# A change to a kernel

A Trainium2 kernel in raw Bass. Each change is traced through the code before it is run; then its result is given, and at the end why.

## The inputs

From the reference program:

~~~python
D_MODEL = 1024
BATCH = 1
SEQ = 256
DEPTH = 2
CHUNK = 64
N_MIXERS = 2
N_LAYERS_A = (DEPTH + N_MIXERS - 1) // N_MIXERS
N_LAYERS_B = DEPTH // N_MIXERS
CONV_A_WIDTH = 31
CONV_B_WIDTH = 3
N_GROUPS = 4
EXPERTS_PER_GROUP = 8
N_EXPERTS = N_GROUPS * EXPERTS_PER_GROUP
TOP_K = 2
D_EXPERT = D_MODEL // 2
ROUTE_BLOCK = 128
ALPHA = (2.0 * DEPTH) ** 0.25
BETA = (8.0 * DEPTH) ** -0.25
LN_EPS = 1e-5
HEAD_DIM = 64
ROPE_THETA = 10000.0
A_HEADS = 8
A_CONFIGS = ((128, 1), (512, 4), (2048, 16))
B_HEADS = 8
B_KV_HEADS = 2
B_WINDOW = 128
C_HEADS = 8
IDX_HEADS = 8
IDX_DIM = 64
TOPK_MAX = 256
QUERY_BLOCK = 128
BAND_BLOCK = 128
D_FF = 2816
DN_ALPHA = (2 * DEPTH) ** 0.25
DN_BETA = (8 * DEPTH) ** -0.25
A_W = A_HEADS * HEAD_DIM
B_QW = B_HEADS * HEAD_DIM
B_KW = B_KV_HEADS * HEAD_DIM
C_W = C_HEADS * HEAD_DIM
D_IN = sum(IN_SIZES)
_drawn_inputs = setup_inputs
def setup_inputs(seed=0):
    out = dict(first_inputs(seed))
    for name, value in second_inputs(seed + 1).items():
        if name != "x":
            out[name + "_2"] = value
    return out
def setup_inputs(seed=0):
    import zlib
    import numpy as np
    out = dict(_drawn_inputs(seed))
    spreads = {}
    factors = {'a_b_in': 6.142,
     'a_b_dw': 4.054,
     'a_ln_g': 15.743,
     'a_ln_b': 15.8,
     'a_b_out': 8.837,
     'r_b_group': 11.284,
     'r_b_expert': 7.376,
     'sink_b_2': 23.839,
     'mix_ln_b': 2.694,
     'ffn_ln_g': 2.783,
     'ffn_ln_b': 2.968}
    for name, (base, spread) in spreads.items():
        noise = np.random.default_rng([zlib.crc32(name.encode()), seed]).standard_normal(out[name].shape)
        drawn = base * np.exp(spread * noise) if base else spread * noise
        out[name] = __import__('jax').numpy.asarray(drawn.astype(out[name].dtype))
    for name, factor in factors.items():
        out[name] = (out[name] * factor).astype(out[name].dtype)
    return out
~~~

## The kernel

This version passes the check below. Parts that the changes do not touch are left out, as marked.

~~~python
from collections import namedtuple
from contextlib import ExitStack
import numpy as np
import concourse.bass as bass
from concourse import mybir
F32 = mybir.dt.float32
F32R = mybir.dt.float32r
U32 = mybir.dt.uint32
I32 = mybir.dt.int32
ALU = mybir.AluOpType
ACT = mybir.ActivationFunctionType
AX = mybir.AxisListType.X
P = 128
T = 256
D = 1024
KC = 8
# ... lines 17 to 27 left out
AREA = 13312
# ... lines 29 to 36 stand in the diff
CAP = 64
# ... lines 38 to 112 left out
    def mark(self, name, *label, by=1):
        if name not in self.sems:
            self.sems[name] = self.make(name)
        assert self.owner.setdefault(name, self.now) == self.now, (name, label)
        self.count[name] = self.count.get(name, 0) + by
        if self.blank:
            self.value[name, label] = self.count[name]
        assert self.value[name, label] >= self.count[name], (name, label)
        return self.sems[name], by
    def at(self, name, *label):
        if self.blank and (name, label) not in self.value:
            return None, 1
        assert self.value[name, label] > 0
        return self.sems[name], self.value[name, label]
# ... lines 127 to 201 left out
def program(nc, I, out):
    with ExitStack() as ctx:
        def sb(name, shape, dt=F32):
            return ctx.enter_context(nc.sbuf_tensor(name, shape, dt))
        sig = Signals(lambda name: ctx.enter_context(nc.semaphore(name)))
        mark, at = sig.mark, sig.at
# ... lines 208 to 240 left out
        YB = [ctx.enter_context(nc.psum_tensor(f"y{i}", [P, 512], F32)) for i in range(4)]
        WB = [ctx.enter_context(nc.psum_tensor(f"w{i}", [P, 512], F32)) for i in range(4)]
# ... lines 243 to 245 left out
        ca = small[:, 8:16]
# ... lines 247 to 266 left out
        cact = area(10496, KC, 32)
# ... lines 268 to 277 left out
        lg = area(0, 2, 40)
# ... lines 279 to 350 left out
        def want_ada(l, cb, kc):
            wanted.append(("ada", l, cb, kc))
# ... lines 353 to 371 left out
        def want_hybrid(key, l):
# ... lines 373 to 377 left out
            for step in projs:
# ... lines 379 to 385 left out
                elif step[0] == "dup":
                    name, i = step[1]
                    c0, wide, _ = small_at[name]
                    want_unit((key, "w", c0), W[:, c0:c0 + wide], KC, wide,
                              lambda w, i=i: w[:, :, 64 * i:64 * i + 64].unsqueeze(2).to_broadcast([P, KC, 2, 64]),
# ... lines 391 to 408 left out
        for kc in range(KC):
            want_ada(0, 0, kc)
        want_stage("a")
        for f in range(KC):
            want_pair(f, 0)
            want_pair(f, 1)
# ... lines 415 to 426 stand in the diff
            j, q = divmod(f, 2)
# ... lines 428 to 433 stand in the diff
        want_experts(1)
# ... lines 435 to 439 left out
        piece_of, unit_list = {}, [w for w in wanted if w[0] == "unit"]
# ... lines 441 to 446 left out
        def load_units(upto, seen):
            for i in range(len(units), min([upto] + [x for x in fenced if x > seen] + [len(unit_list)])):
                _, key, src, k, n, cut, shape = unit_list[i]
                parts, view = block(src, k, n) if k else (src, lambda r: r)
                if key not in piece_of:
                    piece_of[key] = len(pieces)
                    pieces.append({"parts": parts, "units": []})
                pieces[piece_of[key]]["units"].append(i)
                units.append(Unit(piece_of[key], lambda r, cut=cut, view=view: cut(view(r)), shape))
        n_seen = 0
        for w in wanted:
# ... lines 458 to 462 left out
            elif w[0] == "ada":
                _, l, cb, kc = w
                piece_of[w] = len(pieces)
                pieces.append({"parts": [(lambda r: r, I["ada_w"][l, kc * P:(kc + 1) * P, cb * 2048:(cb + 1) * 2048])],
                               "units": []})
            elif w[0] == "up":
# ... lines 469 to 474 left out
                piece_of[w] = len(pieces)
# ... lines 476 to 478 left out
            elif w[0] == "down":
# ... lines 480 to 484 left out
                piece_of[w] = len(pieces)
                pieces.append({"parts": [(lambda r: r, src.rearrange("(p k) n -> p (k n)", p=P))], "units": []})
        assert len(units) == len(unit_list)
        def in_ring(key):
            return ring[:, piece_of[key] % NSLOT, :]
# ... lines 490 to 499 left out
        norms = ["mix0", "ffn0", "mix1", "ffn1"] + [f"n{l}{j}" for l in range(DEPTH) for j in range(3)]
        y_of = {"mix0": "a_out", "ffn0": ("moe", 0), "mix1": "b_out", "ffn1": ("moe", 1)}
# ... lines 502 to 513 left out
        for l in range(DEPTH):
# ... lines 515 to 523 stand in the diff
        def low_done(i):
# ... lines 525 to 527 left out
        def turned_at(n, t, f):
            if n == "ffn0":
                return WB[2 * t + f // 4][:, f % 4 * P:f % 4 * P + P]
            if t == 0:
                return YB[f // 4][:, f % 4 * P:f % 4 * P + P]
            spare = WB[2:4] if n in ("n00", "n10") else WB[1:3]
            return [YB[2], spare[0], YB[3], spare[1]][f // 2][:, f % 2 * P:f % 2 * P + P]
# ... lines 535 to 544 left out
        def a_pair(f):
            return (YB[3][:, 0:T], YB[1][:, 0:T]) if f == 0 else (WB[f % 2][:, 0:T], WB[f % 2][:, T:2 * T])
# ... lines 547 to 551 left out
        def down_read(l, e_):
            return at("ring_read", piece_of["down", l, e_, 1]) if e_ else at("ring_read", "early", l)
# ... lines 554 to 559 left out
        def sync_engine(sp):
            def late(l):
                sp.wait_ge(*at("late_blocks", l))
                any_ = sp.value_load(blk_n[0:1, 0:1], min_val=0, max_val=1)
                with sp.If(any_ != 0):
                    sp.drain().then_inc(late_all[l], 1)
                    sp.wait_ge(late_all[l], 5)
                    with sp.Fori(0, 3) as r:
                        with sp.Fori(0, E) as x:
                            here = sp.value_load(blk_n[0:1, bass.ds(r * E + x + 1, 1)], min_val=0, max_val=1)
                            with sp.If(here != 0):
                                for h in range(2):
                                    for u, nm in enumerate(("e_w_gate", "e_w_up")):
# ... lines 573 to 596 left out
            for n, piece in enumerate(pieces):
                if n in ln_before:
                    name = ln_before[n]
                    before = norms.index(name) - 1
# ... lines 601 to 607 stand in the diff
                    sp.dma_start(rb[:, :, :].rearrange("o l n -> o (l n)"), I["router_b"]).then_inc(*mark("in_more", 0, by=16))
                    sp.dma_start(wr[:, :, :, :].rearrange("p l k n -> p (l k n)"), I["routers"]).then_inc(*mark("in_more", 0, by=16))
                    sp.dma_start(sinkr[:, :], I["sink_b_2"].rearrange("l h -> (l h)").unsqueeze(0).to_broadcast([P, 16])).then_inc(
# ... lines 611 to 613 left out
                if n >= NSLOT:
# ... lines 615 to 617 left out
                    else:
                        sp.wait_ge(*at("ring_read", pieces[n - NSLOT].get("read", n - NSLOT)))
                for view, src in piece["parts"]:
                    sp.dma_start(view(ring[:, n % NSLOT, :]), src).then_inc(*mark(f"ring{n % NSLOT}", n, by=16))
                for l in range(DEPTH):
                    if n == piece_of["down", l, E - 1, 1] and not sig.blank:
# ... lines 624 to 630 left out
        def tensor_engine(pe):
            def ada(l, cb, kc):
                n = piece_of["ada", l, cb, kc]
# ... lines 634 to 643 stand in the diff
                                    start=kc == 0, stop=kc == KC - 1)
# ... lines 645 to 656 stand in the diff
            def spread(l, which, banks):
                pe.wait_ge(*at("ada_col", l, 1 + which))
                for h in range(2):
                    for q in range(4):
                        c = 8 * (GM if which == 0 else GF) + 4 * h + q
                        ins = pe.matmul(banks[h][:, q * P:(q + 1) * P], mcol[:, l, c:c + 1].to_broadcast([P, P]), ident, start=True, stop=True)
# ... lines 663 to 671 left out
            def router_shift(l):
                pe.wait_ge(*at("route_v", "router", l))
# ... lines 674 to 682 left out
            def router(l, n):
                for t in range(2):
                    for h in range(2):
                        pe.wait_ge(*at("norm_v", n, "scale", t, h))
# ... lines 687 to 692 left out
                    o = YB[1 + t][:, 0:40]
                    for kc in range(KC):
                        if kc % 4 == 0:
                            pe.wait_ge(*at("route_v" if (t, kc) == (1, 4) else "route_s", "n_t", l, t, kc // 4))
# ... lines 697 to 781 left out
            def out_rows(key, between=lambda k: None):
                i0 = first[key]
                for k in range(KC - 3):
                    pe.wait_ge(*low_done(i0 + k))
                    pe.wait_ge(*at("z_hi", key, k))
                    pe.wait_ge(*at("z_lo", key, k))
                    row(k, KC, i0 + k, *z_tiles(key, k))
                    between(k)
                last_rows(key, KC, i0 + KC - 3, lambda k: z_tiles(key, k))
            def mixer_a():
# ... lines 792 to 818 left out
                for f in range(KC):
                    if f >= 2:
                        pe.wait_ge(*at("a_u", f - 2))
                    if f == 0:
                        first_two_x(i0)
                    else:
                        proj(a_pair(f)[0], i0 + 2 * f)
                        proj(a_pair(f)[1], i0 + 2 * f + 1)
                    if f == 5:
                        ada_turn(0, 1)
                    if f == 7:
                        ada_turn(0, 2)
                    for s in range(ADA_AT[f], ADA_AT[f + 1]):
                        ada(*ADA_ORDER[s // 8], s % 8)
# ... lines 833 to 864 stand in the diff
                    b = WB[2 * f % 4]
                    if f >= 2:
                        pe.wait_ge(*at("b_u", f - 2))
                    if f == 0:
                        pe.wait_ge(*at("x_part", 0, 1))
                        first_two([YB[0][:, 0:T], YB[1][:, 0:T]], i0, "ffn0")
# ... lines 871 to 873 left out
                    b = WB[2 * f % 4 + 1]
# ... lines 875 to 891 stand in the diff
                pe.matmul(b[:, 32:64], ones[:, :], oo[:, 0, :], start=True, stop=False)
                pe.matmul(b[:, 32:64], tri, oo[:, 1, :], start=False, stop=True)
                pe.matmul(b[:, 64:96], ones[:, :], oo[:, 0, :], start=True, stop=False)
# ... lines 895 to 901 stand in the diff
                    i = banks[0] % 4
# ... lines 903 to 907 left out
                def gather_half(part, q):
# ... lines 909 to 911 left out
                    for k in range(2):
                        kc = 2 * q + k
                        for t in range(2):
                            for j, a in enumerate((vh, vl)):
                                if part == 0 and kc == 0:
                                    pe.wait_ge(*at("route_s" if j == 0 else "route_v", "v_hi" if j == 0 else "v_lo", l, t))
# ... lines 918 to 920 left out
                def gather(g, kc):
# ... lines 922 to 925 left out
                    for t in range(2):
                        for j, a in enumerate((vh, vl)):
# ... lines 928 to 930 left out
                def up(e_):
# ... lines 932 to 939 left out
                    for h in range(2):
# ... lines 941 to 943 left out
                        else:
                            for v in range(2):
                                np_ = piece_of["up", l, e_, 2 * h + v]
# ... lines 947 to 994 left out
                def combine(p):
# ... lines 996 to 998 left out
                    for t in range(2):
                        for dh in range(2):
                            for j, a in enumerate((yh, yl)):
                                ins = pe.matmul(YB[2 * t + dh][:, :], ct[:, i, t * P:(t + 1) * P], a[:, i, dh, :],
                                                start=p == 0 and j == 0, stop=p == E // 2 - 1 and j == 1)
                        ins.then_inc(*mark("combined", l, p, t))
                def add_residual():
                    pe.wait_ge(*at("x_new", n, 1))
                    for t in range(2):
                        for h in range(2):
                            pe.matmul(YB[2 * t + h][:, :], ident, xa[:, t, h * 512:(h + 1) * 512], start=False, stop=False)
                def spread_norm(name, v, h):
                    b = bank("ln_scaled", name, v, h)
                    for q in range(4):
                        ins = pe.matmul(b[:, q * P:(q + 1) * P], col(name[0:3] + ("_ln_g", "_ln_b")[v], 8 * l + 4 * h + q).to_broadcast([P, P]),
                                        ident, start=True, stop=True)
                    ins.then_inc(*mark("scale_rows", name, v, h))
                def spread_scale(h):
                    b = bank("row_made", h)
                    pe.wait_ge(*at("fold_b", 0))
                    for q in range(4):
                        c = 4 * h + q
                        ins = pe.matmul(b[:, q * P:(q + 1) * P], ab_b[:, 0, c:c + 1].to_broadcast([P, P]), ident, start=True, stop=True)
# ... lines 1022 to 1024 left out
                for e_ in range(E + 3):
# ... lines 1026 to 1038 stand in the diff
                    if e_ < E:
# ... lines 1040 to 1052 left out
            def late(l):
# ... lines 1054 to 1056 left out
                with pe.If(any_ != 0):
                    pe.drain().then_inc(late_all[l], 1)
                    pe.wait_ge(late_all[l], 5)
                    with pe.Fori(0, 3) as r:
                        with pe.Fori(0, E) as x:
                            here = pe.value_load(blk_n[0:1, bass.ds(r * E + x + 1, 1)], min_val=0, max_val=1)
                            with pe.If(here != 0):
# ... lines 1064 to 1092 left out
                                for t in range(2):
                                    for dh in range(2):
                                        pe.matmul(YB[2 * t + dh][:, :], ct_late[0:64, t * P:(t + 1) * P], ye[0:64, 0, dh, :], start=False,
# ... lines 1096 to 1119 left out
            def hybrid(key, l, n):
# ... lines 1121 to 1140 left out
                for s in steps:
# ... lines 1142 to 1174 left out
                    elif s[0] == "index":
# ... lines 1176 to 1184 left out
                        pe.matmul(YB[h % 4][:, 128:384], q[:, 128:256], k[:, 0:256], start=True, stop=True).then_inc(
# ... lines 1186 to 1225 left out
                    elif s[0] == "scores":
# ... lines 1227 to 1236 left out
                        for q in range(2):
                            p = 64 * q
                            b = YB[2 * (c % 2) + q]
# ... lines 1240 to 1275 left out
                out_rows((key, "out"))
            pe.wait_ge(*at("in_const", 0))
            for kc in range(NSLOT):
                ada(0, 0, kc)
            to_feature_x()
            for kc in range(NSLOT, KC):
                ada(0, 0, kc)
            ada_turn(0, 0)
            pe.wait_ge(*at("ones", 0))
# ... lines 1285 to 1293 stand in the diff
            router_shift(1)
# ... lines 1295 to 1306 left out
        def weight_highs(ac, upto):
            while made["s"] < upto:
# ... lines 1309 to 1312 left out
                for l, fence in enumerate(fences):
# ... lines 1314 to 1327 left out
        def vector_engine(ve):
            def ada_col(l, cb):
                ve.wait_ge(*at("ada_turned", l, cb))
                src = ada_cols(l, cb)[:, :].rearrange("p (j g r) -> p j g r", j=4, g=4)[:, :, :, 0]
                dst = mcol[:, l, cb * 16:(cb + 1) * 16].rearrange("p (g j) -> p j g", g=4)
                ve.tensor_tensor(dst, src, colr("ada_b", 48 * l + 16 * cb, 16).rearrange("p (g j) -> p j g", g=4), ALU.add).then_inc(
                    *mark("ada_col", l, cb))
            def spread(l, which, banks):
                for h in range(2):
                    ve.wait_ge(*at("gate_rows", l, which, h))
                    bank = YB[2 + h] if (l, which) == (1, 0) else WB[banks[h]]
                    ve.tensor_scalar(gb[:, h * 512:(h + 1) * 512], bank[:, :], 1.0, None, ALU.add).then_inc(
                        *mark("gate_wide", l, which, h))
            def fold_x():
                ve.wait_ge(*at("ada_col", 0, 0))
                ve.tensor_scalar(ab[:, 0, :], mvec(0, SCM), 1.0, None, ALU.add).then_inc(*mark("ab", "x", 0))
                ve.tensor_copy(ab[:, 1, :], mvec(0, SHM)).then_inc(*mark("ab", "x", 1))
            def fold_mix(l):
                if l == 0:
                    ve.wait_ge(*at("in_more", 0))
                    ve.wait_ge(*at("aff_s", 3))
                    ve.wait_ge(*at("aff_v", 2, 1))
                else:
                    ve.wait_ge(*at("xg_s", 0, 3, 6))
                    ve.wait_ge(*at("xg_v", 0, 3, 7))
                ve.wait_ge(*at("ada_col", l, 2))
                ve.wait_ge(*at("ada_col", l, 1))
                g, b = colr("mix_ln_g", 8 * l, 8), colr("mix_ln_b", 8 * l, 8)
                ve.tensor_scalar(ab[:, 2, :], mvec(l, SCF), 1.0, None, ALU.add).then_inc(*mark("ab", l, 2))
                ve.wait_ge(*at("ab", l, 2))
                ve.tensor_tensor(ab[:, 0, :], ab[:, 2, :], g, ALU.mult).then_inc(*mark("ab", l, 0))
                ve.tensor_tensor(ab[:, 3, :], ab[:, 2, :], b, ALU.mult).then_inc(*mark("ab", l, 3))
                ve.wait_ge(*at("ab", l, 3))
                ve.tensor_tensor(ab[:, 1, :], ab[:, 3, :], mvec(l, SHF), ALU.add).then_inc(*mark("ab", l, 1))
                ve.wait_ge(*at("ab", l, 0))
                ve.tensor_tensor(wr_n, wr[:, l, :, :], ab[:, 0, :].unsqueeze(2).to_broadcast([P, KC, 40]), ALU.mult).then_inc(
                    *mark("route_v", "router", l))
# ... lines 1365 to 1388 left out
            def norm(n, gate):
# ... lines 1390 to 1392 left out
                def half(t, h):
# ... lines 1394 to 1407 left out
                    if gate is not None:
                        ve.scalar_tensor_tensor(v, y[:, :], gate / ALPHA, xs, ALU.mult, ALU.add).then_inc(*mark("norm_v", n, "gated", t, h))
                        ve.wait_ge(*at("norm_v", n, "gated", t, h))
                    else:
                        ve.tensor_tensor(v, y[:, :], gb[:, h * 512:(h + 1) * 512], ALU.mult).then_inc(
                            *mark("norm_v", n, "gated", t, h))
                        ve.wait_ge(*at("norm_v", n, "gated", t, h))
                        ve.tensor_tensor(v, v, xs, ALU.add).then_inc(*mark("norm_v", n, "added", t, h))
                        ve.wait_ge(*at("norm_v", n, "added", t, h))
                    ve.bn_stats(st[:, t, h, :], v).then_inc(*mark("norm_v", n, "stats", t, h))
                for t in range(2):
# ... lines 1419 to 1430 left out
                    else:
                        ve.wait_ge(*at("rstd", n, t))
                        ve.wait_ge(*at("norm_v", n, "mean", t))
# ... lines 1434 to 1437 left out
            def stats(n, t, eps):
                ve.wait_ge(*at("norm_v", n, "stats", t, 1))
                ve.bn_aggr(mv[:, t, :], st[:, t, :, :].rearrange("p a b -> p (a b)")).then_inc(*mark("norm_v", n, "mean", t))
                ve.wait_ge(*at("norm_v", n, "mean", t))
# ... lines 1442 to 1453 left out
            def norm_moe(l, nxt):
                n = f"ffn{l}"
                weight_lows(ve, first[nxt] + 1)
                for t in range(2):
                    ve.wait_ge(*at("combined", l, E // 2 - 1, t))
                    for h in range(2):
                        ve.bn_stats(st[:, t, h, :], YB[2 * t + h][:, :]).then_inc(*mark("norm_v", n, "stats", t, h))
# ... lines 1461 to 1471 left out
            def x_part(t):
                for h in range(2):
# ... lines 1474 to 1476 left out
                    ve.scalar_tensor_tensor(xa[:, t, part], YB[2 * t + h][:, :], mv[:, t, 0:1], lnp[:, 0, part], ALU.subtract,
# ... lines 1478 to 1491 left out
            def last_unit(key):
                return first[key] + KC - 1 if key in ("a_out", "b_out") or key[1] == "out" else first[key] + 65
            def mixer_a():
                todo = []
                def add_tap(j, f):
                    if j == 0:
                        ve.wait_ge(*at("a_u", f))
# ... lines 1499 to 1507 left out
                for f in range(KC):
                    weight_lows(ve, i0 + 2 * f + 4)
                    ve.wait_ge(*at("a_sig", f))
                    ve.scalar_tensor_tensor(uA[:, f, 30:30 + T], a_pair(f)[0], col("a_b_in", f), tmpA[:, f % 4, :], ALU.add,
                                            ALU.mult).then_inc(*mark("a_u", f))
                    if f == 6:
                        ada_col(0, 1)
                    if f < CONV_V:
                        todo.extend((j, f) for j in range(CW))
                    if f == KC - 1:
                        ve.wait_ge(*at("a_u", f))
# ... lines 1519 to 1525 left out
                    del todo[:8]
# ... lines 1527 to 1533 stand in the diff
                        *mark("a_mid", f))
# ... lines 1535 to 1540 left out
                for k in range(KC):
                    weight_lows(ve, first["a_out"] + min(k + AHEAD + 1, KC))
# ... lines 1543 to 1552 left out
                            ve.tensor_tensor(xa[:, t, :], xa[:, t, :], bias_gated, ALU.add).then_inc(*mark("bias_v", 1 + t))
# ... lines 1554 to 1560 stand in the diff
                ve.tensor_copy(ang, posi).then_inc(*mark("angle", 0))
# ... lines 1562 to 1568 left out
                for i, cst in enumerate(split_const(TWO_PI, 4, 10)):
# ... lines 1570 to 1576 left out
                ve.wait_ge(*at("angle", 9))
# ... lines 1578 to 1583 stand in the diff
                    ve.tensor_tensor(uB[:, f, 2:2 + T], WB[2 * f % 4][:, T:2 * T] if f else YB[1][:, 0:T], tmpB[:, f % 4, :],
                                     ALU.mult).then_inc(*mark("b_u", f))
                    if f in (1, 2):
                        for h in range(2):
# ... lines 1588 to 1594 stand in the diff
                    ve.tensor_scalar(zB[:, f, :], uB[:, f, 0:T], col("b_w_dw", f), None, ALU.mult).then_inc(*mark("b_conv", f, 0))
# ... lines 1596 to 1601 left out
                    ve.wait_ge(*at("b_gate", f))
# ... lines 1603 to 1608 stand in the diff
                        ve.wait_ge(*at("route_v", l, *prior[0]))
                    prior[0] = label
                    make().then_inc(*mark("route_v", l, *label))
                prior = [None]
                t_tok = [None, None]
                def both(name, make, after=None):
                    for t in range(2):
                        if t_tok[t] is not None:
                            ve.wait_ge(*at("route_v", l, *t_tok[t]))
                        if after is not None:
                            ve.wait_ge(*at("route_s", l, after, t))
                        t_tok[t] = (name, t)
                        make(t).then_inc(*mark("route_v", l, name, t))
# ... lines 1622 to 1627 left out
                ve.wait_ge(*at("w_used", first["a_out" if l == 0 else "b_out"] + KC - 1))
                for t in range(2):
                    if t:
                        ve.wait_ge(*at("route_pe", "turned", l, 1, 1))
                        ve.tensor_copy(n_t[:, 1, 4:8, :].rearrange("p f n -> p (f n)"), WB[3][:, :]).then_inc(
                            *mark("route_v", "n_t", l, 1, 1))
                    ve.wait_ge(*at("route_s", "v_hi", l, t))
                    ve.tensor_tensor(in_chunks(vl[:, t, :]), by_four(vv[:, t, :]), in_chunks(vh[:, t, :].bitcast(F32)), ALU.subtract).then_inc(*mark("route_v", "v_lo", l, t))
                for t in range(2):
                    ve.wait_ge(*at("route_pe", "logits", l, t))
                    ve.tensor_copy(lg[:, t, :], YB[1 + t][:, 0:40]).then_inc(*mark("route_v", l, "lg"))
                t_tok[0] = t_tok[1] = ("lg",)
                both("gmax", lambda t: ve.max(m8[:, t, 0, :], lg[:, t, 0:8]))
                both("gidx", lambda t: ve.max_index(ix[:, t, 0, :], m8[:, t, 0, :], lg[:, t, 0:8]))
# ... lines 1642 to 1644 left out
                both("lgp", lambda t: ve.tensor_tensor(lg[:, t, 8:40], lg[:, t, 8:40], pen[:, t, :], ALU.add))
                both("emax", lambda t: ve.max(m8[:, t, 1, :], lg[:, t, 8:40]))
                both("eidx", lambda t: ve.max_index(ix[:, t, 1, :], m8[:, t, 1, :], lg[:, t, 8:40]))
# ... lines 1648 to 1661 left out
                ve.wait_ge(*at("route_v", l, "cnt"))
                for t in range(2):
                    for j in range(2):
                        i = 2 * t + j
                        ve.tensor_tensor_reduce(jk[:, i, :], oh_[:, t, j, :], cum[:, t, :], 1.0, 0.0, ALU.mult, ALU.add,
                                                rk[:, i:i + 1]).then_inc(*mark("route_v", l, "rk", i))
# ... lines 1668 to 1672 left out
                def choose_half(part):
                    cols = slice(T * part, T * part + T)
                    ve.wait_ge(*at("route_v", l, "sg0"))
# ... lines 1676 to 1682 left out
                def choose(g):
# ... lines 1684 to 1690 left out
                    ve.wait_ge(*at("route_v", l, "sg3"))
# ... lines 1692 to 1714 left out
                def many_tokens():
# ... lines 1716 to 1724 left out
                    ve.wait_ge(*at("route_v", l, "most"))
# ... lines 1726 to 1734 left out
                def gathered(g, kc):
                    u = g % 2
                    ve.wait_ge(*at("gathered", l, g, kc))
                    if g >= 2 and kc == 1:
                        ve.wait_ge(*at("ring_read", piece_of["up", l, 8 * (g - 2) + 7, 3]))
# ... lines 1740 to 1752 left out
                for e_ in range(E + 3):
                    if e_ < E:
                        i = e_ % 2
                        ve.wait_ge(*at("silu", l, e_))
                        b = bank_of(("up", e_))
# ... lines 1758 to 1772 left out
                    if e_ < E:
# ... lines 1774 to 1779 left out
                        ve.tensor_tensor(he[:, i, :, :, :].rearrange("p c h s -> p (c h) s"), b[:, 0:T].rearrange("p (a s) -> p a s", a=4),
                                         wrow[:, e_ // 2 % 2, 64 * i:64 * i + 64].unsqueeze(1).to_broadcast([P, 4, CAP]),
# ... lines 1782 to 1787 left out
                    if e_ < E:
# ... lines 1789 to 1800 left out
                            weigh(1, e_ - 2)
# ... lines 1802 to 1808 stand in the diff
                            h = e_ - 25
                            ve.wait_ge(*at("scale_rows", h))
                            ve.wait_ge(*at("ring_read", piece_of["up", 0, 23, 3]))
# ... lines 1812 to 1814 left out
            def fold_b():
                ve.wait_ge(*at("ada_col", 1, 0))
# ... lines 1817 to 2047 left out
            ve.tensor_copy(cact, ca.unsqueeze(2).to_broadcast([P, KC, 32])).then_inc(*mark("act_c", 0))
# ... lines 2049 to 2051 left out
            for a in range(8):
                ve.tensor_tensor(cw4[a], const[:, C_SAME:C_SAME + 32].unsqueeze(1).to_broadcast([P, GROUPS, 32]),
                                 dw4[:, a, :].unsqueeze(2).to_broadcast([P, GROUPS, 32]), ALU.mult).then_inc(*mark("cw4", a))
# ... lines 2055 to 2099 left out
        def scalar_engine(ac):
# ... lines 2101 to 2126 left out
            def ada_row(l, cb):
                ac.wait_ge(*at("ring_read", piece_of["ada", l, cb, KC - 1]))
                if (l, cb) != (0, 0):
                    ac.wait_ge(*at("ada_turned", *((l, cb - 1) if cb else (0, 2))))
                ac.copy(mrow, ada_sum(l, cb)[:, :]).then_inc(*mark("ada_row", l, cb))
            def mixer_a():
                i0 = first["a"]
                def shift(f):
                    n = f - CONV_V
                    ac.wait_ge(*at("a_u", f))
# ... lines 2137 to 2148 left out
                for f in range(KC):
                    weight_highs(ac, i0 + 2 * f + 4)
                    if f >= 4:
                        ac.wait_ge(*at("a_u", f - 4))
# ... lines 2153 to 2155 left out
                    if f == 1:
                        ac.activation(xa[:, :, :], xa[:, :, :], ACT.Copy, scale=ALPHA).then_inc(*mark("x_scaled", 0))
                        ac.dma_start(const[:, NFIRST:], I["consts"][:, NFIRST:]).then_inc(*mark("in_rest", 0, by=16))
                    if f == 4:
                        ada_row(0, 1)
                    if f == 6:
                        ada_row(0, 2)
                    if CONV_V <= f < KC - 1:
                        shift(f)
                    if f == KC - 1:
                        ac.wait_ge(*at("a_u", f))
# ... lines 2167 to 2170 left out
                        ins.then_inc(*mark("shifted_s", 0))
# ... lines 2172 to 2178 stand in the diff
                    ac.wait_ge(*at("a_mid", f))
                    if f == 0:
# ... lines 2181 to 2187 stand in the diff
                        *mark("a_z", f))
                    z_high("a_out", f, hh[:, f, :], sqA[:, f, :], "a_z", f)
                    if f >= 2:
                        weight_highs(ac, first["a_out"] + f + 1)
            def weight_out(key):
                for k in range(KC):
                    weight_highs(ac, first[key] + min(k + AHEAD + 1, KC))
# ... lines 2195 to 2200 stand in the diff
                    ac.wait_ge(*at("w_used", i0 + 3 * f + 1))
                    ac.copy(tmpB[:, f % 4, :], (WB[2 * f % 4] if f else YB[0])[:, 0:T]).then_inc(*mark("b_raw", f))
# ... lines 2203 to 2211 left out
            def moe(l, n):
# ... lines 2213 to 2222 left out
                def gathered(g, kc):
                    u = g % 2
                    ac.wait_ge(*at("gathered", l, g, kc))
                    if g >= 2 and kc == 0:
                        ac.wait_ge(*at("ring_read", piece_of["up", l, 8 * (g - 2) + 7, 3]))
# ... lines 2228 to 2238 left out
                for t in range(2):
# ... lines 2240 to 2243 left out
                    ac.wait_ge(*at("norm_v", n, "scale", t, 1))
                    ac.copy(in_chunks(vh[:, t, :]), by_four(vv[:, t, :])).then_inc(*mark("route_s", "v_hi", l, t))
                for t in range(2):
                    ac.wait_ge(*at("route_v", l, "gneg", t))
                    ac.activation(ef[:, t, 0:4], lg[:, t, 0:4], ACT.Exp, bias=sc[:, t, 7:8], accum_out=sc[:, t, 1:2]).then_inc(
                        *mark("route_s", l, "gsum", t))
                for t in range(2):
                    ac.wait_ge(*at("route_v", l, "eneg", t))
                    ac.activation(sc[:, t, 3:4], m8[:, t, 1, 1:2], ACT.Exp, bias=sc[:, t, 0:1]).then_inc(*mark("route_s", l, "e2", t))
# ... lines 2253 to 2259 stand in the diff
                        ac.wait_ge(*at("ring_read", piece_of["up", l, e_, 3]))
                        if e_ >= 2:
                            ac.wait_ge(*at("hd_turned", l, e_ - 2))
                        ac.activation(hd[:, i, :].rearrange("p (c q) -> p q c", c=2), by_two(bank_of(("up", e_))[:, 0:T]), ACT.Silu).then_inc(*mark("silu", l, e_))
# ... lines 2264 to 2316 left out
            def hybrid(key, l):
# ... lines 2318 to 2324 left out
                for s in steps:
# ... lines 2326 to 2361 left out
                    elif s[0] == "index":
# ... lines 2363 to 2366 left out
                        ac.activation(sm[:, h % 2, :], YB[h % 4][:, 0:384], ACT.Relu).then_inc(*mark("idx_relu", key, h))
# ... lines 2368 to 2400 left out
            ac.dma_start(posi, I["positions_2"].to_broadcast([P, T])).then_inc(*mark("in_pos", 0, by=16))
            ac.wait_ge(*at("in_vecs", 0))
            ac.activation(ca, colr("c", 0, 8), ACT.Silu).then_inc(*mark("silu_c", 0))
# ... lines 2404 to 2431 left out
        def pool_engine(po):
# ... lines 2433 to 2436 left out
            def new_x(n):
                for t in range(2):
                    po.wait_ge(*at("norm_v", n, "scale", t, 1))
# ... lines 2440 to 2447 left out
            def mixer_a():
                def shift(f):
                    n = f - CONV_V
                    po.wait_ge(*at("a_u", f))
# ... lines 2452 to 2460 left out
                po.dma_start(bias_rows, I["a_b_out"].to_broadcast([P, D])).then_inc(*mark("in_bias", 0, by=16))
# ... lines 2462 to 2464 left out
                po.tensor_tensor(rsd, var, nhalf.to_broadcast([P, 2]), ALU.pow).then_inc(*mark("a_rsd", 0))
# ... lines 2466 to 2549 left out
        late_pe, late_ve, late_ac, late_dma, late_in, late_step = [
            ctx.enter_context(nc.semaphore("late_" + name)) for name in ("pe", "ve", "ac", "dma", "in", "step")]
# ... lines 2552 to 2605 left out
~~~

## The check

Each version is built for the chip and then run in the instruction-level simulator with its race detector on. The run must end, and the outputs must be finite and agree with the reference within bounds. A version can fail by a data race, a semaphore race, a deadlock, NaN or inf, wrong values, a read of memory that it has not written, or a refusal by the build. The simulator fills memory that was never written with NaN and refuses most reads of bytes that still belong to an earlier tile.

## Change 1, to the kernel above

~~~diff
--- before.py
+++ after.py
@@ -29,8 +29,8 @@
 UNITS = 3
 AHEAD = 2
 SEG = ((0, 128), (128, 384))
-ADA_ORDER = ((0, 1), (0, 2), (1, 0))
-ADA_AT = (0, 2, 4, 6, 8, 12, 16, 20, 24)
+ADA_ORDER = ((0, 1), (0, 2))
+ADA_AT = (0, 2, 4, 6, 8, 10, 12, 14, 16)
 C_ID, C_INV, C_SAME, C_PERM, C_MA, C_MB, C_MC, C_IO, C_IG, C_TRI, C_I5 = 0, 128, 129, 161, 289, 673, 1057, 1441, 1473, 1505, 1633
 NFIRST = 161
 NCONST = 2145
@@ -415,12 +415,12 @@
             for s in range(ADA_AT[f], ADA_AT[f + 1]):
                 want_ada(*ADA_ORDER[s // 8], s % 8)
         for kc in range(KC):
-            want_ada(1, 1, kc)
+            want_ada(1, 0, kc)
         want_stage("a_out")
         for k in range(KC):
             want_row("a_out", I["a_w_out"][0], k)
         for kc in range(KC):
-            want_ada(1, 2, kc)
+            want_ada(1, 1, kc)
         want_experts(0)
         want_stage("b")
         for f in range(KC):
@@ -428,6 +428,9 @@
             want_cols("b_in", I["b_w_in"][0], D + 256 * j, q)
             want_cols("b_in", I["b_w_in"][0], 2 * D + 256 * j, q)
             want_cols("b_in", I["b_w_in"][0], 256 * j, q)
+            if 1 <= f < 5:
+                for kc in range(2 * f - 2, 2 * f):
+                    want_ada(1, 2, kc)
         want_stage("b_out")
         for k in range(KC):
             want_row("b_out", I["b_w_out"][0], k)
@@ -515,9 +518,9 @@
             for j in range(3):
                 h_bias[f"n{l}{j}"] = colr("ln_b_2", 8 * (3 * l + j), 8)
         def ada_sum(l, cb):
-            return YB[2] if (l, cb) in ((0, 2), (1, 1)) else YB[0]
+            return YB[2] if (l, cb) in ((0, 2), (1, 0)) else YB[0]
         def ada_cols(l, cb):
-            return {(0, 2): YB[3], (1, 1): WB[1]}.get((l, cb), YB[1])
+            return {(0, 2): YB[3], (1, 0): WB[1]}.get((l, cb), YB[1])
         def shift_last(copy, r, g):
             f = KC - 1
             return copy(u4[32 * r:32 * r + 32, (f - CONV_V) % SHIFTED, g, :], uA[32 * g:32 * g + 32, f, r:r + UW])
@@ -601,7 +604,7 @@
                     sp.wait_ge(*x_done(norms[before]))
                     for i in range(2):
                         sp.dma_start(lnp[:, i, :], ln_src[name][i].to_broadcast([P, D])).then_inc(*mark("in_ln", name, by=16))
-                for l, after in enumerate((piece_of["ada", 1, 2, 4], piece_of["up", 1, 1, 1])):
+                for l, after in enumerate((piece_of["ada", 1, 1, 4], piece_of["up", 1, 1, 1])):
                     if n == after:
                         early_loads(l)
                 if n == 2 * NSLOT:
@@ -634,10 +637,13 @@
                 if kc == 0:
                     if (l, cb) == (0, 0):
                         pe.wait_ge(*at("act_c", 0))
+                    elif (l, cb) == (1, 1):
+                        pe.wait_ge(*at("norm_v", "mix0", "gated", 0, 1))
                     elif (l, cb) == (1, 2):
-                        pe.wait_ge(*at("norm_v", "mix0", "gated", 0, 1))
+                        pe.wait_ge(*at("act_c", 1))
+                        pe.wait_ge(*at("b_raw", 0))
                     elif (l, cb) != (0, 2):
-                        pe.wait_ge(*at("ada_row", *{(0, 1): (0, 0), (1, 0): (0, 1), (1, 1): (0, 2)}[l, cb]))
+                        pe.wait_ge(*at("ada_row", *{(0, 1): (0, 0), (1, 0): (0, 2)}[l, cb]))
                 pe.wait_ge(*at(f"ring{n % NSLOT}", n))
                 for g in range(4):
                     ins = pe.matmul(ada_sum(l, cb)[32 * g:32 * g + 32, :], cact[:, kc, :], ring[:, n % NSLOT, g * 512:(g + 1) * 512],
@@ -645,12 +651,14 @@
                 ins.then_inc(*mark("ring_read", n))
             def ada_turn(l, cb):
                 pe.wait_ge(*at("ada_row", l, cb))
-                if (l, cb) in ((0, 1), (1, 0)):
-                    pe.wait_ge(*at("ada_col", 0, cb - 1 if cb else 1))
+                if (l, cb) == (0, 1):
+                    pe.wait_ge(*at("ada_col", 0, 0))
+                elif (l, cb) == (1, 0):
+                    pe.wait_ge(*at("a_u", KC - 1))
                 elif (l, cb) == (1, 1):
-                    pe.wait_ge(*at("a_u", KC - 1))
+                    pe.wait_ge(*at("route_v", 0, "lg"))
                 elif (l, cb) == (1, 2):
-                    pe.wait_ge(*at("route_v", 0, "lg"))
+                    pe.wait_ge(*at("b_u", 0))
                 for j in range(4):
                     ins = pe.transpose(ada_cols(l, cb)[:, j * P:(j + 1) * P], mrow[:, j * P:(j + 1) * P], ident)
                 ins.then_inc(*mark("ada_turned", l, cb))
@@ -833,32 +841,30 @@
                     if f >= CONV_V + 2:
                         conv(f - 2)
                 conv(KC - 2)
-                ada_turn(1, 0)
                 for kc in range(2):
-                    ada(1, 1, kc)
+                    ada(1, 0, kc)
                 for f in range(KC - 2):
                     add_up(f)
                 conv(KC - 1)
                 for f in range(KC - 2, KC):
                     add_up(f)
                 for kc in range(2, 4):
-                    ada(1, 1, kc)
+                    ada(1, 0, kc)
                 for f in range(KC):
                     pe.wait_ge(*at("a_sq", f))
                     for t in range(2):
                         ins = pe.matmul(WB[2 + t][:, 0:1], sqA[:, f, t * P:(t + 1) * P], ones[:, 0:1], start=f == 0, stop=f == KC - 1)
                 ins.then_inc(*mark("a_sq_sum", 0))
                 for kc in range(4, KC):
-                    ada(1, 1, kc)
+                    ada(1, 0, kc)
                 pe.wait_ge(*at("a_rsd", 0))
                 for t in range(2):
                     ins = pe.matmul(WB[0][:, t * P:(t + 1) * P], rsd[:, t:t + 1].to_broadcast([P, P]), ident, start=True, stop=True)
                 ins.then_inc(*mark("a_rsd_rows", 0))
                 spread(0, 0, WB[2:4])
-                pe.wait_ge(*at("ada_row", 1, 1))
+                pe.wait_ge(*at("ada_row", 1, 0))
                 pe.wait_ge(*at("ada_col", 0, 2))
-                pe.wait_ge(*at("ada_col", 1, 0))
-                out_rows("a_out", lambda k: ada_turn(1, 1) if k == 2 else None)
+                out_rows("a_out", lambda k: ada_turn(1, 0) if k == 2 else None)
             def mixer_b():
                 i0 = first["b"]
                 for f in range(KC):
@@ -875,17 +881,23 @@
                     if f >= 2:
                         pe.wait_ge(*at("b_gate", f - 2))
                     proj(b[:, 0:T], i0 + 3 * f + 2)
+                    if 1 <= f < 5:
+                        for kc in range(2 * f - 2, 2 * f):
+                            ada(1, 2, kc)
+                    if f == 6:
+                        ada_turn(1, 2)
                     if f == 3:
                         pe.wait_ge(*at("x_part", 1, 1))
                         spread(1, 0, YB[2:4])
                 pe.wait_ge(*at("gate_wide", 1, 0, 1))
+                pe.wait_ge(*at("ada_col", 1, 2))
                 out_rows("b_out")
             def moe(l, n):
                 key = ("moe", l)
                 router(l, n)
                 if l == 0:
                     for kc in range(4, 6):
-                        ada(1, 2, kc)
+                        ada(1, 1, kc)
                 pe.wait_ge(*at("route_v", l, "oo", 1))
                 b = WB[2]
                 pe.matmul(b[:, 0:32], tri, oo[:, 0, :], start=True, stop=True)
@@ -895,7 +907,7 @@
                 pe.matmul(b[:, 64:96], ones[:, :], oo[:, 1, :], start=False, stop=True).then_inc(*mark("route_pe", "ranks", l))
                 if l == 0:
                     for kc in range(6, KC):
-                        ada(1, 2, kc)
+                        ada(1, 1, kc)
                 banks = [0]
                 freed = {}
                 def bank(name, *label):
@@ -1026,13 +1038,13 @@
                     if e_ < E:
                         up(e_)
                     if l == 0 and e_ == 1:
-                        ada_turn(1, 2)
+                        ada_turn(1, 1)
                     if 1 <= e_ <= E:
                         down(e_ - 1)
                     if e_ % 2 == 1 and e_ >= 3:
                         if e_ == 3:
                             pe.wait_ge(*at("norm_v", "mix0" if l == 0 else "mix1", "gated", 1, 1))
-                            pe.wait_ge(*at("ada_col", 1, 2))
+                            pe.wait_ge(*at("ada_col", 1, 1))
                         combine((e_ - 3) // 2)
                         if e_ == 17:
                             add_residual()
@@ -1285,9 +1297,9 @@
             mixer_a()
             router_shift(0)
             for kc in range(4):
-                ada(1, 2, kc)
+                ada(1, 1, kc)
             pe.wait_ge(*at("gate_wide", 0, 0, 1))
-            pe.wait_ge(*at("ada_col", 1, 1))
+            pe.wait_ge(*at("ada_col", 1, 0))
             moe(0, "mix0")
             to_feature_later("ffn0")
             mixer_b()
@@ -1527,7 +1539,6 @@
                 for j, g in todo:
                     add_tap(j, g)
                 ada_col(0, 2)
-                ada_col(1, 0)
                 ve.wait_ge(*at("a_sum", 0))
                 for f in range(KC):
                     ve.scalar_tensor_tensor(accA[:, f, :], WB[0][:, 0:T], -1.0 / D, accA[:, f, :], ALU.mult, ALU.add).then_inc(
@@ -1554,7 +1565,7 @@
                     if k == 4:
                         fold_mix(0)
                     if k == 5:
-                        ada_col(1, 1)
+                        ada_col(1, 0)
             def rotary_tables():
                 ve.wait_ge(*at("in_pos", 0))
                 ve.wait_ge(*at("in_const", 0))
@@ -1578,6 +1589,7 @@
                 ve.tensor_scalar(cos[:, :], cos[:, :], -2.0, 1.0, ALU.mult, ALU.add).then_inc(*mark("angle", 10))
             def mixer_b():
                 i0 = first["b"]
+                ve.tensor_copy(cact, ca.unsqueeze(2).to_broadcast([P, KC, 32])).then_inc(*mark("act_c", 1))
                 for f in range(KC):
                     weight_lows(ve, i0 + 3 * f + 5)
                     ve.wait_ge(*at("b_raw", f))
@@ -1588,7 +1600,8 @@
                             new_x("ffn0", f - 1, h)
                     if f == 4:
                         spread(1, 0, None)
-                        fold_mix(1)
+                    if f == KC - 1:
+                        ada_col(1, 2)
                     ve.wait_ge(*at("b_u", f))
                     if f == 0:
                         ve.wait_ge(*at("b_pad", 0))
@@ -1603,6 +1616,8 @@
                     ve.tensor_tensor(zB[:, f, :], zB[:, f, :], gbB[:, f, :], ALU.mult).then_inc(*mark("b_z", f))
                 for k in range(KC):
                     weight_lows(ve, first["b_out"] + min(k + AHEAD + 1, KC))
+                    if k == 3:
+                        fold_mix(1)
             def moe(l, n):
                 def v(label, make):
                     if prior[0] is not None:
@@ -1802,7 +1817,7 @@
                         if e_ == 4:
                             many_tokens()
                         if l == 0 and e_ == 1:
-                            ada_col(1, 2)
+                            ada_col(1, 1)
                         if l == 0 and e_ == 24:
                             fold_b()
                         if l == 0 and e_ in (25, 26):
@@ -2172,7 +2187,6 @@
                     if f >= CONV_V + 3:
                         conv_out(f - 3)
                 conv_out(KC - 3)
-                ada_row(1, 0)
                 conv_out(KC - 2)
                 conv_out(KC - 1)
                 for f in range(KC):
@@ -2181,7 +2195,7 @@
                         ac.wait_ge(*at("a_sum", 0))
                     ac.activation(sqA[:, f, :], accA[:, f, :], ACT.Square).then_inc(*mark("a_sq", f))
                 ac.wait_ge(*at("a_sq_sum", 0))
-                ada_row(1, 1)
+                ada_row(1, 0)
                 for f in range(KC):
                     ac.wait_ge(*at("a_unit", f))
                     ac.activation(sqA[:, f, :], accA[:, f, :], ACT.Silu, bias=col("a_ln_b", f), scale=col("a_ln_g", f)).then_inc(
@@ -2195,6 +2209,8 @@
             def mixer_b():
                 i0 = first["b"]
                 for f in range(KC):
+                    if f == 5:
+                        ada_row(1, 2)
                     weight_highs(ac, i0 + 3 * f + 4)
                     if f >= 4:
                         ac.wait_ge(*at("b_u", f - 4))
@@ -2253,7 +2269,7 @@
                 for q in (0, 2):
                     gathered_half(0, q)
                 if l == 0:
-                    ada_row(1, 2)
+                    ada_row(1, 1)
                 for e_ in range(E + 3):
                     if e_ < E:
                         i = e_ % 2
~~~

### Trace

1. Hunks in order.
 - Constants: `ADA_ORDER` loses (1,0); `ADA_AT` becomes (0,2,4,6,8,10,12,14,16).
 - Wanted list: (1,0) loads before `a_out`, (1,1) before the experts, and (1,2) inside the `b` loop at f=1..4, two pieces each.
 - `ada_sum`/`ada_cols`: (1,0) now takes YB[2]/WB[1]; (1,1) and (1,2) take YB[0]/YB[1].
 - Sync queue: `early_loads(0)` is keyed on the piece for ("ada",1,1,4).
 - PE `ada`: the kc==0 waits are renamed; (1,2) waits for `act_c` 1 and `b_raw` 0.
 - PE `ada_turn`: waits on `ada_col` 0,0, `a_u` 7, `route_v` lg or `b_u` 0.
 - PE `mixer_a` tail: `ada_turn(1,0)` is removed and the (1,1) pieces become (1,0).
 - PE `mixer_b`: `ada(1,2,...)` at f=1..4, turn at f=6, and a wait on `ada_col` 1,2 before `out_rows`.
 - PE `moe` and top level: (1,2) becomes (1,1), and `ada_col` 1,1 becomes 1,0.
 - Vector: `ada_col` calls are renamed, `cact` is rewritten with `act_c` 1, `ada_col(1,2)` runs at f=7, and `fold_mix(1)` moves to k==3.
 - Scalar: `ada_row` calls are renamed, and `ada_row(1,2)` runs at f=5 of `mixer_b`.

2. The new schedule of `mixer_a` on PE is run by hand. The unchanged lines are `if f == 5: ada_turn(0, 1)`, `if f == 7: ada_turn(0, 2)`, and after them `for s in range(ADA_AT[f], ADA_AT[f + 1]): ada(*ADA_ORDER[s // 8], s % 8)`.
 - f=0: s=0,1, so (0,1) kc 0,1.
 - f=3: s=6,7, so (0,1) kc 6,7; block (0,1) is complete.
 - f=4: s=8,9, so (0,2) kc 0,1.
 - f=5: `ada_turn(0,1)`, then s=10,11, so (0,2) kc 2,3.
 - f=6: s=12,13, so (0,2) kc 4,5.
 - f=7: `ada_turn(0,2)` first, then s=14,15, so (0,2) kc 6,7.
 The largest s is 15, and 15//8 = 1 is a legal index of the two-entry `ADA_ORDER`. Under the old table, f=4 ran s=8..11 and f=5 ran s=12..15, so (0,2) was complete two trips before its turn.

3. Question: does `ada_turn(0,2)` at f=7 need the two pieces that PE issues after it? Its first line is `pe.wait_ge(*at("ada_row", l, cb))`. The mark for `ada_row` 0,2 comes from the scalar engine: `ac.copy(mrow, ada_sum(l, cb)[:, :]).then_inc(*mark("ada_row", l, cb))`. Before it stands `ac.wait_ge(*at("ring_read", piece_of["ada", l, cb, KC - 1]))`, which is the piece of (0,2) with kc=7. That `ring_read` increment is made by `ins.then_inc(*mark("ring_read", n))` inside `ada(0,2,7)`, which is s=15. PE issues it only after `ada_turn(0,2)` in the same f=7 trip.

4. Could another increment satisfy the ACT wait? `mark` asserts one owner per semaphore, so `ring_read` is incremented only by PE. `at` returns the count reached at that label in PE's own order. All PE increments before the f=7 turn sum to less than that count, because kc=6 and kc=7 each add one later. The PE sequencer stands at a wait; the reordering that the Trainium skill's tensor page describes is only an LDWEIGHTS pulled ahead of in-flight matmuls, so the later matmuls do not get past the wait.

5. Does ACT get there by another road? In ACT's `mixer_a`, `if f == 6: ada_row(0, 2)` is the only printed call for this block, and it waits at that point. ACT therefore stops in trip 6 for `ring_read` of (0,2,7). PE stops in trip 7 for `ada_row` 0,2, if it does not stop sooner on something ACT owes. Vector later needs `a_sig` from ACT and stops too. The cycle is PE turn → ACT `ada_row(0,2)` → PE `ada(0,2,7)` → PE turn. It holds on every schedule.

6. Is block (0,1) safe? ACT's `ada_row(0,1)` at f=4 needs kc=7, which PE issues at f=3. The turn at f=5 follows. `ada_turn(0,1)` waits for `ada_col` 0,0, which `ada_turn(0,0)` before `mixer_a` enables. That one closes.

7. Does the piece order offer any other exit? The wanted loop uses the same `ADA_AT`, so pieces (0,2,6) and (0,2,7) are loaded at the position of f=7, matching PE's consumption. The data arriving does not matter, since PE never reaches the matmul that reads it.

8. Places after the stop, briefly. For (1,0), `ada` waits for `ada_row` 0,2 before overwriting YB[2], and its turn into WB[1] waits for `a_u` 7, the last reader of that pair. For (1,1), `ada` into YB[0] waits for `norm_v` mix0 gated 0,1, the order that (1,2) had before; its turn into YB[1] waits for `route_v` lg, which reads YB[1].

9. For (1,2), YB[0] is read by `b_raw` 0, and `pe.wait_ge(*at("b_raw", 0))` covers it. YB[1] is read by `b_u` 0 and the turn waits for that. ACT's `ada_row(1,2)` at f=5 needs kc=7, issued by PE at f=4 (range(6,8)). PE's turn at f=6 comes after that, and Vector's `ada_col(1,2)` at f=7 comes after the turn. Here every producer precedes its consumer, in contrast to step 2. `out_rows` waits for `ada_col` 1,2.

10. `cact` is written again at area offset 10496 with no wait in front. Which tensors share these bytes during `mixer_b` stands in left-out lines, so aliasing is open. `fold_mix(1)` at k==3 follows `ada_col(1,2)` on Vector, and `router_shift(1)` waits for its `route_v` mark. The operands are ordinary SBUF copies and matmuls into PSUM, so no rule on engine or memory is touched.

11. Weighing. The possible aliasing of `cact` in `mixer_b` would be met much later and is unproved. The wait cycle in `mixer_a` is closed by printed lines, is certain, and comes first. The forecast is a deadlock: PE in `ada_turn(0,2)` at f=7 and ACT in `ada_row(0,2)` at f=6 wait on each other, because the slower `ADA_AT` leaves kc 6 and 7 of (0,2) behind the turn.

Verdict before the run: it deadlocks (chance of passing: 2 in 100).

### Result

The version deadlocked.

~~~text
DeadlockException: Deadlock detected!
simulate(): machine quiescent with 54 timeline(s) still parked — deadlock:
  core 0 I-134: parked on SemWait { wait: SyncWait { sync_type: semaphore, id: 155, ant_name: Some("w_low"), wait_mode: sem_ge_imm, wait_value: Some(17), wait_reg: None }, receive_overhead_ns: 0 }
  core 0 I-18246: parked on SemWait { wait: SyncWait { sync_type: semaphore, id: 204, ant_name: Some("w_high"), wait_mode: sem_ge_imm, wait_value: Some(17), wait_reg: None }, receive_overhead_ns: 7 }
  core 0 I-22731: parked on SemWait { wait: SyncWait { sync_type: semaphore, id: 125, ant_name: Some("ring_read"), wait_mode: sem_ge_imm, wait_value: Some(24), wait_reg: None }, receive_overhead_ns: 4 }
  core 0 I-2460: parked on SemWait { wait: SyncWait { sync_type: semaphore, id: 202, ant_name: Some("ada_row"), wait_mode: sem_ge_imm, wait_value: Some(3), wait_reg: None }, receive_overhead_ns: 29 }
[cut]
~~~

## Trying a fix

Steps 3 to 5 found this fault: `ring_read` 24 is the scalar engine's wait for the eighth piece of the third block, and `ada_row` 3 is the tensor engine's wait in `ada_turn(0, 2)`. The message is cut, and the owners of `w_low` and `w_high` 17 are unnamed. Block (0,2) must be issued before the turn.

~~~diff
--- before.py
+++ after.py
@@ -31,5 +31,5 @@
 SEG = ((0, 128), (128, 384))
 ADA_ORDER = ((0, 1), (0, 2))
-ADA_AT = (0, 2, 4, 6, 8, 10, 12, 14, 16)
+ADA_AT = (0, 2, 4, 6, 8, 12, 16, 16, 16)
 C_ID, C_INV, C_SAME, C_PERM, C_MA, C_MB, C_MC, C_IO, C_IG, C_TRI, C_I5 = 0, 128, 129, 161, 289, 673, 1057, 1441, 1473, 1505, 1633
 NFIRST = 161
~~~

The table again issues s=8..11 at f=4 and s=12..15 at f=5, so the scalar copy at f=6 and the turn at f=7 find all of block (0,2) issued. The wanted list reads the same table, so load order still matches. The later order of (1,0), (1,1) and (1,2) closes on the printed lines. The open risk is the second write of `cact` in `mixer_b`, whose bytes may belong to another tensor; the first stop hid it. Chance of passing: 70 in 100.

The patched version passed the check.

The pass confirms that block (0,2), issued in full by the end of trip 5, lets both waits finish; the patched version was not run on a chip. The patch cures the fault. It gives up the even spread of (0,2): four pieces each at f=4 and f=5, none at f=6 and f=7. The moves of (1,0), (1,1) and (1,2) stay. Moving the tensor engine's turn past s=15 would be another place to mend, since the cycle runs through the turn. No run tested the `cact` rewrite alone.

## Why change 1 failed

The rule comes from the code: `ada_row(0, 2)` needs `ring_read` of the kc=7 piece, and `ada_turn(0, 2)` needs `ada_row` of the same block, so all eight pieces have to be issued without waiting for either call. Before the change `ADA_AT` reached 16 after trip 5, which put them ahead of both.

A chip would hang too: the same semaphore waits can never be met, and the Trainium skill's page "Debugging Trainium Hangs" names an unsatisfiable set of waits as a usual cause. Not run there.

The trace in hindsight. Steps 2 and 3 decided it, and both hold. Step 5's remark that Vector stops for want of `a_sig` rests on left-out ACT lines, and the printed part of the message does not name that wait. In Vector's loop `weight_lows` stands before the `a_sig` wait, so a wait there is also possible. Step 8's reading of the later WB[1] use rests partly on left-out lines. Step 10 left the aliasing of `cact` open. The patched version keeps that rewrite and its `act_c` 1 mark, and it passed, so in the simulator the doubt caused no failure; the area map stays unseen.

To carry over. When a schedule table that spreads producer pieces over loop trips is changed, recount in which trip, and at which place inside it, the last piece is issued. Compare that with every unmoved call, on each engine, that waits for the complete block.
